# A change to a kernel

A Trainium2 kernel in raw Bass. Each change is traced through the code before it is run; then its result is given, and at the end why.

## The inputs

From the reference program:

~~~python
D_MODEL = 1024
BATCH = 1
SEQ = 128
DEPTH = 1
DEC_BATCH = 1
DEC_SEQ = 256
PAST_LEN = 128
GRID_W = 64
HEAD_DIM = 64
ATTN_HEADS = 8
KV_HEADS = 2
GQA_GROUP = ATTN_HEADS // KV_HEADS
ATTN_WIDTH = ATTN_HEADS * HEAD_DIM
KV_WIDTH = KV_HEADS * HEAD_DIM
ATTN_IN = ATTN_WIDTH + 2 * KV_WIDTH
ATTN_SCALE = HEAD_DIM ** -0.5
Q_BLOCK = 128
ROPE_THETA = 10000.0
ROPE_HALF = HEAD_DIM // 2
ROPE_FREQS = ROPE_HALF // 2
RWKV_HEAD = 64
RWKV_HEADS = 8
RWKV_WIDTH = RWKV_HEADS * RWKV_HEAD
DECAY_RANK = 64
ICLR_RANK = 64
GATE_RANK = 128
RWKV_SIZES = (RWKV_WIDTH, RWKV_WIDTH, RWKV_WIDTH, DECAY_RANK, DECAY_RANK, ICLR_RANK, ICLR_RANK, GATE_RANK)
RWKV_IN = 3 * RWKV_WIDTH + 2 * DECAY_RANK + 2 * ICLR_RANK + GATE_RANK
D_IN = ATTN_IN + RWKV_IN
MIX_WIDTH = ATTN_WIDTH + RWKV_WIDTH
DECAY_SCALE = 0.606531
GN_EPS = 64e-5
N_EXPERTS = 64
TOP_K = 6
N_GROUPS = 8
TOPK_GROUPS = 4
EXPERT_FF = 256
SHARED_FF = 256
ROUTED_SCALE = 2.5
EPS = 1e-6
f32 = jnp.float32
~~~

The reference program's inputs, by name, type and shape:

~~~text
x_prompt: float32 [1, 128, 1024]
x_sample: float32 [1, 256, 1024]
c: float32 [1, 1024]
cache_k: float32 [1, 1, 128, 2, 64]
cache_v: float32 [1, 1, 128, 2, 64]
state_rwkv: float32 [1, 1, 2, 8, 64, 64]
c_ctx: float32 [1024]
w_ada: float32 [1, 1024, 6144]
b_ada: float32 [1, 6144]
g_pre_mix: float32 [1, 1024]
g_post_mix: float32 [1, 1024]
g_pre_ffn: float32 [1, 1024]
g_post_ffn: float32 [1, 1024]
w_in: float32 [1, 1024, 2688]
w_out: float32 [1, 1024, 1024]
q_gain: float32 [1, 64]
k_gain: float32 [1, 64]
mu_prev: float32 [1, 1920]
mu_next: float32 [1, 1920]
decay_w0: float32 [1, 2, 512]
decay_w2: float32 [1, 2, 64, 512]
iclr_a0: float32 [1, 2, 512]
iclr_a2: float32 [1, 2, 64, 512]
gate_g2: float32 [1, 128, 512]
k_k: float32 [1, 512]
k_a: float32 [1, 512]
r_k: float32 [1, 8, 64]
lnx_g: float32 [1, 512]
lnx_b: float32 [1, 512]
router_w: float32 [1, 1024, 64]
router_b: float32 [1, 64]
expert_wg: float32 [1, 64, 1024, 256]
expert_wu: float32 [1, 64, 1024, 256]
expert_wd: float32 [1, 64, 256, 1024]
shared_wg: float32 [1, 1024, 256]
shared_wu: float32 [1, 1024, 256]
shared_wd: float32 [1, 256, 1024]
~~~

## The kernel

This version passes the check below. Parts that the changes do not touch are left out, as marked.

~~~python
from contextlib import ExitStack
import numpy as np
import concourse.bass as bass
from concourse import mybir
F32 = mybir.dt.float32
I32 = mybir.dt.int32
U32 = mybir.dt.uint32
ALU = mybir.AluOpType
ACT = mybir.ActivationFunctionType
AX = mybir.AxisListType
P = 128
D = 1024
KC = D // P
TT = 3
T = TT * P
NQ = 4
AIN = 768
NCH = 4
NZ = 15
DECAY_SCALE = 0.606531
GN_EPS = 64e-5
EPS = 1e-6
LEVELS = (2, 4, 8, 16, 32, 64)
E_N = 64
TOP_K = 6
ROUTED_SCALE = 2.5
FF = 256
BIG = 1 << 20
NB = E_N // 4
OVER = P * E_N
C_GPRE, C_QG, C_KG, C_MP, C_MN, C_W0, C_A0, C_KK, C_KA, C_RK = 0, 8, 9, 10, 25, 40, 48, 56, 60, 64
C_N = 68
CONSTS = [("ident", P), ("blk", P), ("nm0", P), ("nm1", P), ("st0", P), ("st1", P), ("in0", P),
          ("in1", P), ("ones", P), ("hm0", 384), ("hm1", 384), ("bones", 2), ("nscale", 1),
          ("nbias", 1), ("eps", 1), ("gneps", 1)]
EARLY = [("cos", T), ("sin", T), ("rot", P), ("dup0", P), ("dup1", P), ("hsum", 9 * 18), ("hbc", 9 * P)]
def offsets(parts):
    out, at = {}, 0
    for name, n in parts:
        out[name] = (at, n)
        at += n
    return out, at
OFF_C, N_C = offsets(CONSTS)
OFF_E, N_E = offsets(EARLY)
# ... lines 45 to 95 left out
Z_ORDER = [10, 11, 12, 13, 14, 5, 6, 7, 8, 9, 0, 1, 2, 3, 4]
CHUNKS = [(AIN + 10 * P, 5), (AIN + 5 * P, 5), (AIN, 5), (0, 6)]
I_DI, I_ATT, I_V, I_END = 15, 31, 36, 37
BLOCKS = ((0, 1, 2), (0, 2, 1))
def rep(ap, n):
    return ap.unsqueeze(1).to_broadcast([ap.shape[0], n, ap.shape[1]])
def wide(ap, n):
    return ap.unsqueeze(2).to_broadcast([ap.shape[0], ap.shape[1], n])
def program(nc, A, O):
    ctx = ExitStack()
    with ctx:
        def sb(name, cols, dt=F32, parts=P):
            return ctx.enter_context(nc.sbuf_tensor(name, [parts, cols], dt))
        names = {}
        def sem(name):
            if name not in names:
                names[name] = ctx.enter_context(nc.semaphore(name))
            return names[name]
        ps = ctx.enter_context(nc.psum_tensor("ps", [P, 8, 512], F32))
# ... lines 115 to 117 left out
        modrow = sb("modrow", 2 * 512)
        adarow = sb("adarow", 2 * 1024)
        small = sb("small", 685)
        arena = sb("arena", 43312)
        def cst(n):
            o, w = OFF_C[n]
            return const[:, o:o + w]
        def erl(n):
            o, w = OFF_E[n]
            return early[:, o:o + w]
        def ar(at, n):
            return arena[:, at:at + n]
        def sm(at, n=1):
            return small[:, at:at + n]
        w2d, w2a, g2 = (early[:, N_E + 512 * i:N_E + 512 * i + 512] for i in range(3))
        res = early[:, 0:3 * D].rearrange("p (t n) -> p t n", t=TT)
        R3, R4 = 21552, 33840
# ... lines 135 to 141 left out
        X = [ar(1024 * d, 1024).rearrange("p (u t) -> p u t", u=8) for d in range(2)]
        LT = [ar(2048 + 1024 * d, 1024).rearrange("p (u t) -> p u t", u=8) for d in range(2)]
        Y = [ar(4096 + 1024 * d, 1024).rearrange("p (u t) -> p u t", u=8) for d in range(2)]
        MT = [ar(6144 + 1024 * d, 1024).rearrange("p (u t) -> p u t", u=8) for d in range(2)]
        RB = [ar(8192 + 1024 * d, 1024).rearrange("p (u t) -> p u t", u=8) for d in range(2)]
        RK = [ar(10240 + 1024 * d, 1024).rearrange("p (u t) -> p u t", u=8) for d in range(2)]
# ... lines 148 to 157 left out
        Sp = [ar(19504 + 512 * d, 512).rearrange("p (j t) -> p j t", j=4) for d in range(2)]
        bktok = [ar(s, 1024).rearrange("p (a t) -> p a t", a=8) for s in (20528, 16944)]
        rwT = ar(18480, 1536).rearrange("p (a t) -> p a t", a=4)
        ring = [ar(R3 + 4096 * i, 4096).rearrange("p (c n) -> p c n", c=KC) for i in range(3)]
        aM, bM, kM, rM = (ar(R3 + 3072 * i, 3072).rearrange("p (a t) -> p a t", a=8) for i in range(4))
        xin = ar(R4, 3072).rearrange("p (t n) -> p t n", t=3)
        zs = ar(R4, 5760).rearrange("p (a t) -> p a t", a=NZ)
        SD = [ar(R4 + 512 * d, 512).rearrange("p (j t) -> p j t", j=4) for d in range(2)]
# ... lines 166 to 177 left out
        MB = ar(4096, 6144).rearrange("p (a s n) -> p a s n", a=3, s=2)
        h2 = ar(12336, 3072).rearrange("p (t n) -> p t n", t=3)
        h2T = ar(15408, 3072).rearrange("p (c t) -> p c t", c=KC)
        wtmp = ar(R4 + 4096, 512)
        csil = sm(0, 16).rearrange("p (c s) -> p c s", s=2)
        cvec = sm(16, 16)
        mcol = sm(32, 32).rearrange("p (a s c) -> p a s c", a=2, s=2)
        Acol = sm(64, 16).rearrange("p (s c) -> p s c", s=2)
        ss, rstd = sm(80, 3), sm(83, 3)
# ... lines 187 to 195 left out
        zero = sm(684).to_broadcast([P, P])
        mod_d = nc.dram_tensor("mod_scratch", [2, 6 * D], F32).ap()
        h2_d = nc.dram_tensor("h2_scratch", [T, D], F32).ap()
# ... lines 199 to 201 left out
        def s13(u):
            return slot13[u].rearrange("p (c n) -> p c n", c=KC)
        def sd(u):
            return slotd[u].rearrange("p (c n) -> p c n", c=2)
# ... lines 206 to 239 left out
        def gate(u):
            return ix[u][:, 2:3].bitcast(F32)
        yk_d = nc.dram_tensor("expert_rows", [T * TOP_K, D], F32).ap()
        list_d = nc.dram_tensor("slot_lists", [T * E_N, 4], I32).ap()
        def cc(at, n=1):
            return col[:, at:at + n]
        win = A["w_in"].rearrange("(p c) n -> p c n", c=KC)
        wada = A["w_ada"].rearrange("(p c) n -> p c n", c=KC)
        w_chunk = [ar(chunk_at[i], KC * P * n).rearrange("p (c n) -> p c n", c=KC)
                   for i, (_, n) in enumerate(CHUNKS)]
        def by(eng, out, in0, in1):
            return eng.tensor_tensor(out.rearrange("p (b t) -> p b t", b=3), in0.rearrange("p (b t) -> p b t", b=3),
                                     in1, ALU.mult)
        block = ctx.enter_context(nc.Block())
        @block.sync
        def _(sp):
            sp.dma_start(cvec, A["cvec"]).then_inc(sem("d_cvec"), 16)
            def ada(n):
                if n >= 3:
                    sp.wait_ge(sem("ada_ps"), n - 2)
                if n >= 2:
                    sp.wait_ge(sem("mod_ev"), n - 1)
                sp.dma_start(ring[n % 3], wada[:, :, n * 512:(n + 1) * 512]).then_inc(sem(f"d_ada{n % 3}"), 16)
                sp.dma_start(adarow[0:2, (n % 2) * 1024:(n % 2 + 1) * 1024],
                             A["adarows"][n, :].partition_broadcast(2)).then_inc(sem(f"d_ada{n % 3}"), 16)
            def chunk(i):
                c0, n = CHUNKS[i]
                sp.dma_start(w_chunk[i], win[:, :, c0:c0 + n * P]).then_inc(sem(f"d_win{i}"), 16)
            ada(0)
            ada(1)
            for t in range(TT):
                sp.dma_start(xin[:, t, :], A["x"][t * P:(t + 1) * P, :]).then_inc(sem("d_x"), 16)
            sp.dma_start(const[:, :], A["c_main"]).then_inc(sem("d_const"), 16)
            sp.dma_start(col[:, :], A["cols"]).then_inc(sem("d_const"), 16)
            for n in range(2, 8):
                ada(n)
            chunk(0)
            sp.dma_start(early[:, 0:N_E], A["c_early"]).then_inc(sem("d_early"), 16)
            sp.dma_start(w2d, A["decay_w2"]).then_inc(sem("d_early"), 16)
# ... lines 279 to 281 left out
            sp.dma_start(cv, A["cache_v"]).then_inc(sem("d_early"), 16)
            for i in range(1, 4):
                chunk(i)
            for n in range(8, 12):
                ada(n)
            sp.wait_ge(sem("kown"), 1)
            sp.dma_start(O["cache_k"], kown).then_inc(sem("d_out"), 16)
            sp.wait_ge(sem("z_act"), I_END)
            sp.dma_start(O["cache_v"], vown[:, 0, :]).then_inc(sem("d_out"), 16)
            sp.wait_ge(sem("zero"), 5)
            for d in range(2):
                for h in range(2):
# ... lines 294 to 298 left out
            for i, n in enumerate(("lnx_g", "lnx_b")):
                sp.dma_start(lnx[:, i, :], A[n].partition_broadcast(P)).then_inc(sem("d_lnx"), 16)
            for d in range(2):
                sp.wait_ge(sem("st_out"), d + 1)
# ... lines 303 to 308 left out
            sp.dma_start(woR, wo[:, 4:8, :]).then_inc(sem("d_wo"), 16)
            sp.wait_ge(sem("o_ps"), 6)
            sp.dma_start(woA, wo[:, 0:4, :]).then_inc(sem("d_wo"), 16)
            for a, sec in enumerate((2, 4, 3)):
                for s in range(2):
                    sp.dma_start(MB[:, a, s, :], mod_d[s, sec * D:(sec + 1) * D].partition_broadcast(P)
                                 ).then_inc(sem("d_mb"), 16)
# ... lines 316 to 323 left out
            sp.dma_start(rec.rearrange("p k w -> p (k w)"), A["c_rec"]).then_inc(sem("d_route"), 16)
            sp.dma_start(rbias, A["router_b"].partition_broadcast(P)).then_inc(sem("d_route"), 16)
            for t in range(TT):
                sp.wait_ge(sem("h2"), t + 1)
                sp.dma_start(h2_d[t * P:(t + 1) * P, :], h2[:, t, :]).then_inc(sem("d_h2"), 16)
            def load_expert(u, e, it):
                sp.dma_start(slot13[u], A["w13"][e]).then_inc(sem(f"d_we{u}"), 16)
                sp.dma_start(slotd[u], A["wd"][e]).then_inc(sem(f"d_we{u}"), 16)
# ... lines 332 to 349 left out
                        sp.wait_ge(sem("over"), (e + b * E_N + 1) * 11)
# ... lines 351 to 366 left out
        @block.gpsimd
        def _(pool):
            pool.memset(sm(684), 0.0).then_inc(sem("zero"), 1)
            def store_mod(n):
                pool.wait_ge(sem("mod_ev"), n + 1)
                pool.dma_start(mod_d[:, n * 512:(n + 1) * 512],
                               modrow[0:2, (n % 2) * 512:(n % 2 + 1) * 512]).then_inc(sem(f"mod_st{n % 2}"), 16)
            for n in range(4):
                store_mod(n)
            pool.wait_ge(sem("mod_st0"), 32)
            pool.wait_ge(sem("mod_st1"), 32)
            for a in range(2):
                for s in range(2):
                    pool.dma_start(mcol[:, a, s, :], mod_d[s, a * D:(a + 1) * D].rearrange("(p c) -> p c", c=KC)
                                   ).then_inc(sem("d_mcol"), 16)
            for n in range(4, 12):
                store_mod(n)
            pool.wait_ge(sem("ei"), 1)
            pool.wait_ge(sem("hb_ev"), 9)
            pool.wait_ge(sem("rope"), 6)
            for dj in range(8):
                ins = pool.tensor_tensor(bM[:, dj, :], aic[:, dj, :], kkb[:, dj % 4, :], ALU.mult)
            ins.then_inc(sem("zero"), 1)
            pool.wait_ge(sem("zero"), 2)
            for d in range(2):
                for j in range(4):
# ... lines 393 to 396 left out
                    ins = by(pool, rM[:, dj, :], zs[:, j, :], e[:, :, 1:P + 1] if d == 0 else iv[:, :, 0:P])
            ins.then_inc(sem("zero"), 1)
            pool.wait_ge(sem("prep"), 4)
            pool.wait_ge(sem("bon_ev"), 1)
            pool.wait_ge(sem("zero"), 3)
            for d in range(2):
                pool.memset(SD[d], 0.0).then_inc(sem("zero"), 1)
            pool.wait_ge(sem("mod_st0"), 96)
            pool.wait_ge(sem("mod_st1"), 96)
            pool.dma_start(list_d, A["c_list"]).then_inc(sem("d_list"), 16)
            pool.wait_ge(sem("sh_up"), 1)
            pool.tensor_tensor(hid[0], sgl[0], sgl[1], ALU.mult).then_inc(sem("sh_hid"), 1)
# ... lines 409 to 416 left out
            for b in range(4):
                pool.memset(xg[b], 0.0).then_inc(sem("zero"), 1)
            pool.wait_ge(sem("d_list"), 16 * (TT * TOP_K + 1))
            pool.dma_start(lists, list_d.rearrange("(b p e) w -> p b e w", b=3, p=P)).then_inc(sem("d_list"), 16)
            pool.wait_ge(sem("d_list"), 16 * (TT * TOP_K + 2))
            pool.wait_ge(sem("d_h2"), 48)
            pool.wait_ge(sem("zero"), 9)
            n_ix = sem("ix")
            last_token, last_row = pool.to_reg(T - 1), pool.to_reg(T * TOP_K - 1)
# ... lines 426 to 438 left out
            def rows(u, e, it, first):
                if not first:
                    pool.wait_ge(sem(f"d_sc{u}"), 16 * it)
                    pool.sem_inc(sem("go"), 1)
                pool.tensor_copy(ix[u], lists[:, 0, bass.ds(e, 1), :].rearrange("p e w -> p (e w)")).then_inc(n_ix, 1)
            def scatter(u, e):
                pool.wait_ge(sem("d_list"), 16 * (TT * TOP_K + 2))
                pool.wait_ge(n_ix, e * 2 + 4)
                pool.wait_ge(sem("yv"), e + 1)
                pool.wait_ge(sem("ya"), e + 1)
                pool.sem_inc(sem("go"), 1)
                pool.indirect_dma_start(out=yk_d, out_offset=bass.IndirectOffsetOnAxis(ap=ix[u][:, 0:1], axis=0),
                                        in_=yb[u % 2], in_offset=None, bounds_check=last_row,
                                        oob_is_err=False).then_inc(sem(f"d_sc{u}"), 16)
# ... lines 453 to 482 left out
                                         ).then_inc(sem("over"), 1)
                        pool.wait_ge(sem("d_h2"), 48)
                        pool.wait_ge(sem("over"), n * 11 + 1)
# ... lines 486 to 490 left out
                        pool.wait_ge(sem("over"), n * 11 + 10)
# ... lines 492 to 496 left out
                        pool.sem_inc(sem("over"), 1)
            pool.sem_inc(sem("scat"), 1)
        @block.scalar
        def _(act):
            n_own = [0]
            def own(ins):
                n_own[0] += 1
                ins.then_inc(sem("act_own"), 1)
                act.wait_ge(sem("act_own"), n_own[0])
            act.wait_ge(sem("d_cvec"), 16)
            act.activation(csil.rearrange("p c s -> p (c s)"), cvec, ACT.Silu).then_inc(sem("csil"), 1)
            act.wait_ge(sem("d_x"), 48)
            for t in range(TT):
                if t:
# ... lines 511 to 514 left out
            act.wait_ge(sem("d_const"), 32)
            act.activation(rstd, ss, ACT.Sqrt, scale=1.0 / D, bias=cst("eps")).then_inc(sem("rt"), 1)
            act.wait_ge(sem("acol"), 1)
            for t in range(TT):
                act.wait_ge(sem("xt_ps"), 2 * t + 2)
# ... lines 520 to 524 left out
            def z(i):
                act.wait_ge(sem("z_ps"), i + 1)
                b = ps[:, 2 + i % 6, 0:T]
                if i < I_DI:
                    j = Z_ORDER[i]
                    act.wait_ge(sem("c1"), 1)
                    ins = act.activation(zs[:, j, :], b, ACT.Copy, scale=c1[:, j:j + 1])
                elif i < I_ATT:
                    a, dj = divmod(i - I_DI, 8)
                    ins = act.activation((wdec, aic)[a][:, dj, :], b, ACT.Sigmoid, bias=cc((C_W0, C_A0)[a] + dj))
                elif i < I_V:
                    ins = act.activation(raw[:, i - I_ATT, :], b, ACT.Copy)
                else:
                    ins = act.activation(vown.rearrange("p a t -> p (a t)"), b, ACT.Copy)
                ins.then_inc(sem("z_act"), 1)
# ... lines 540 to 544 left out
            for i in range(10, I_ATT):
                z(i)
            act.wait_ge(sem("z_act"), I_ATT)
            act.activation(wdec.rearrange("p a t -> p (a t)"), wdec.rearrange("p a t -> p (a t)"), ACT.Exp,
                           scale=-DECAY_SCALE).then_inc(sem("decay"), 1)
# ... lines 550 to 559 left out
            act.activation(rs18, ps[0:18, 0, 0:T], ACT.Sqrt, scale=cst("nscale")[0:18, :],
                           bias=cst("nbias")[0:18, :]).then_inc(sem("nrm"), 1)
            act.wait_ge(sem("ko_ps"), 1)
            act.activation(kown, ps[:, 7, 0:P], ACT.Copy).then_inc(sem("kown"), 1)
# ... lines 564 to 671 left out
            def silu(u, e):
                act.wait_ge(sem("gu_ps"), e + 1)
                if not (isinstance(e, int) and e < 2):
                    act.wait_ge(sem("hid"), e - 1)
                act.activation(sgl[u % 2], ps[:, 2 + u % 2, 0:FF], ACT.Silu).then_inc(sem("sg"), 1)
            def tokens_t(u, e):
                act.wait_ge(sem("xt2"), e + 1)
                if not (isinstance(e, int) and e < 2):
                    act.wait_ge(sem("gu_ps"), e - 1)
                act.activation(xgT[u % 2][:, 4:8, :].rearrange("p c t -> p (c t)"), ps[:, 1, :], ACT.Copy
                               ).then_inc(sem("xta"), 1)
            def out_half(u, e, it):
                act.wait_ge(sem("dn_ps"), e + 1)
                act.wait_ge(sem("ix"), e * 2 + 4)
                if not (isinstance(e, int) and e < 2):
                    act.wait_ge(sem(f"d_sc{(u + 2) % 4}"), 16 * (it + (1 if u >= 2 else 0)))
                act.activation(yb[u % 2][:, 512:1024], ps[:, 6, :], ACT.Copy, scale=gate(u)).then_inc(sem("ya"), 1)
            def hidden_t(u, e):
                act.wait_ge(sem("at2"), e + 1)
                if not (isinstance(e, int) and e < 2):
                    act.wait_ge(sem("dn_ps"), e - 1)
                act.activation(hidT[u % 2].rearrange("p c t -> p (c t)"), ps[:, 4, 0:2 * P], ACT.Copy
                               ).then_inc(sem("hta"), 1)
            def expert(u, e, it, last=False):
                silu(u, e)
                if not last:
                    tokens_t((u + 1) % 4, e + 1)
                if not (isinstance(e, int) and e == 0):
                    out_half((u + 3) % 4, e - 1, it - (1 if u == 0 else 0))
                hidden_t(u, e)
# ... lines 702 to 712 left out
            with act.If(flag > 0):
                for b in range(2):
                    with act.Fori(0, E_N) as e:
                        n = e + b * E_N
                        act.wait_ge(sem("over"), n * 11 + 2)
                        act.activation(xgT[0].rearrange("p c t -> p (c t)"),
                                       ps[:, 0:2, :].rearrange("p a n -> p (a n)"), ACT.Copy).then_inc(sem("over"), 1)
                        act.wait_ge(sem("over"), n * 11 + 4)
                        act.activation(sgl[0], ps[:, 2, 0:FF], ACT.Silu).then_inc(sem("over"), 1)
                        act.wait_ge(sem("over"), n * 11 + 7)
                        act.activation(hidT[0].rearrange("p c t -> p (c t)"), ps[:, 4, 0:2 * P], ACT.Copy
                                       ).then_inc(sem("over"), 1)
                        act.wait_ge(sem("over"), n * 11 + 9)
                        act.activation(yb[0], ps[:, 5:7, :].rearrange("p a n -> p (a n)"), ACT.Copy, scale=gate(0)
                                       ).then_inc(sem("over"), 1)
# ... lines 728 to 735 left out
        def _(dve):
            n_own = [0]
            def own(ins):
                n_own[0] += 1
                ins.then_inc(sem("dve_own"), 1)
                dve.wait_ge(sem("dve_own"), n_own[0])
            told = {}
            def tell(ins, name):
                told[name] = told.get(name, 0) + 1
                ins.then_inc(sem(name), 1)
                dve.wait_ge(sem(name), told[name])
            def mod(n):
                sec = n // 2
                dve.wait_ge(sem("ada_ps"), n + 1)
                dve.wait_ge(sem(f"d_ada{n % 3}"), 32 * (n // 3 + 1))
                if n >= 2:
                    dve.wait_ge(sem(f"mod_st{n % 2}"), 16 * (n // 2))
                out = modrow[0:2, (n % 2) * 512:(n % 2 + 1) * 512]
                b = adarow[0:2, (n % 2) * 1024:(n % 2) * 1024 + 512]
                g = adarow[0:2, (n % 2) * 1024 + 512:(n % 2) * 1024 + 1024]
                if sec in (0, 1, 3):
                    tell(dve.tensor_tensor(out, ps[0:2, n % 2, :], b, ALU.add), "mod_ev")
                else:
                    own(dve.tensor_tensor(out, ps[0:2, n % 2, :], b, ALU.add))
                    tell(dve.scalar_tensor_tensor(out=out, in0=out, scalar=1.0 if sec == 4 else 0.0, in1=g,
                                                  op0=ALU.add, op1=ALU.mult), "mod_ev")
            mod(0)
            mod(1)
            dve.wait_ge(sem("rt"), 1)
            own(dve.reciprocal(rstd, rstd))
            for t in range(TT):
                tell(dve.tensor_scalar(xin[:, t, :], xin[:, t, :], rstd[:, t:t + 1], None, ALU.mult), "xn")
            own(dve.tensor_tensor(c1, cc(C_MP, 15), cc(C_MN, 15), ALU.add))
            tell(dve.tensor_scalar(c1, c1, -1.0, 1.0, ALU.mult, ALU.add), "c1")
            own(dve.tensor_scalar(ka1, cc(C_KA, 4), -1.0, 1.0, ALU.mult, ALU.add))
            for n in range(2, 8):
                mod(n)
            dve.wait_ge(sem("d_mcol"), 64)
            for s in range(2):
                ins = dve.scalar_tensor_tensor(out=Acol[:, s, :], in0=mcol[:, 1, s, :], scalar=1.0,
                                               in1=cc(C_GPRE, 8), op0=ALU.add, op1=ALU.mult)
            tell(ins, "acol")
            for t in range(TT):
                dve.wait_ge(sem("xt_ps"), 2 * t + 1)
# ... lines 780 to 784 left out
            def shift(i):
                j = Z_ORDER[i]
                b = ps[:, 2 + i % 6, :]
                dve.wait_ge(sem("z_act"), i + 1)
                for m, off in ((C_MP, -1), (C_MN, 1)):
                    for lo, hi in ((0, P), (P, T)):
                        a, e = (lo + 1, hi) if off < 0 else (lo, hi - 1)
                        ins = dve.scalar_tensor_tensor(out=zs[:, j, a:e], in0=b[:, a + off:e + off],
                                                       scalar=cc(m + j), in1=zs[:, j, a:e],
                                                       op0=ALU.mult, op1=ALU.add)
                        if (m, lo) == (C_MN, P):
                            tell(ins, "z_dve")
                        else:
                            own(ins)
            for i in range(15):
                shift(i)
            mod(8)
            mod(9)
            dve.wait_ge(sem("decay"), 1)
            dve.wait_ge(sem("zero"), 1)
            for d in range(2):
                for j in range(4):
# ... lines 807 to 816 left out
                    own(dve.tensor_copy(scS[:, 3 * dj:3 * dj + 3], first))
                    own(dve.tensor_copy(scE[:, 3 * dj:3 * dj + 3], last))
            dve.sem_inc(sem("ei"), 1)
            mod(10)
            mod(11)
            dve.wait_ge(sem("nrm"), 2)
            dve.reciprocal(rs18, rs18).then_inc(sem("nrm"), 1)
            for j in range(9):
# ... lines 825 to 844 left out
            def prep(j):
                for d in range(2):
                    dj = 4 * d + j
                    a, e, iv = aic[:, dj, :], Ebuf[:, dj], Ibuf[:, dj]
                    own(dve.tensor_scalar(tmp[d], a, cc(C_KA + j), ka1[:, j:j + 1], ALU.mult, ALU.add))
                    own(dve.tensor_tensor(tmp[d], tmp[d], zs[:, 4 + j, :], ALU.mult))
                    e0, i1 = e[:, :, 0:P], iv[:, :, 1:P + 1]
                    own(by(dve, kM[:, dj, :], tmp[d], i1 if d == 0 else e0))
                own(dve.tensor_tensor(tmp[0], tmp[0], tmp[1], ALU.add))
                tell(dve.scalar_tensor_tensor(out=zs[:, 4 + j, :], in0=tmp[0], scalar=cc(C_RK + j),
                                              in1=zs[:, j, :], op0=ALU.mult, op1=ALU.mult), "prep")
# ... lines 856 to 961 left out
            dve.wait_ge(sem("d_mb"), 144)
# ... lines 963 to 1030 left out
            own(dve.tensor_reduce(flagc[0:1, :], ps[0:1, 1, 0:P], AX.X, ALU.max))
            dve.tensor_scalar(flagi, flagc[0:1, :], float(OVER), None, ALU.is_ge).then_inc(sem("route"), 1)
            def hidden(u, e):
                dve.wait_ge(sem("sg"), e + 1)
                if not (isinstance(e, int) and e < 2):
                    dve.wait_ge(sem("at2"), e - 1)
                dve.tensor_tensor(hid[u % 2], sgl[u % 2], ps[:, 2 + u % 2, FF:2 * FF], ALU.mult
                                  ).then_inc(sem("hid"), 1)
            def tokens_t(u, e):
                dve.wait_ge(sem("xt2"), e + 1)
                if not (isinstance(e, int) and e < 2):
                    dve.wait_ge(sem("gu_ps"), e - 1)
                dve.tensor_copy(xgT[u % 2][:, 0:4, :].rearrange("p c t -> p (c t)"), ps[:, 0, :]
                                ).then_inc(sem("xtv"), 1)
            def out_half(u, e, it):
                dve.wait_ge(sem("dn_ps"), e + 1)
                dve.wait_ge(sem("ix"), e * 2 + 4)
                if not (isinstance(e, int) and e < 2):
                    dve.wait_ge(sem(f"d_sc{(u + 2) % 4}"), 16 * (it + (1 if u >= 2 else 0)))
                dve.tensor_scalar(yb[u % 2][:, 0:512], ps[:, 5, :], gate(u), None, ALU.mult).then_inc(sem("yv"), 1)
            def expert(u, e, it, last=False):
                hidden(u, e)
                if not last:
                    tokens_t((u + 1) % 4, e + 1)
                if not (isinstance(e, int) and e == 0):
                    out_half((u + 3) % 4, e - 1, it - (1 if u == 0 else 0))
# ... lines 1057 to 1072 left out
                        dve.wait_ge(sem("over"), n * 11 + 5)
                        dve.tensor_tensor(hid[0], sgl[0], ps[:, 2, FF:2 * FF], ALU.mult).then_inc(sem("over"), 1)
            def total(t):
                for k in range(TOP_K):
                    dve.wait_ge(sem(f"d_yk{t}{2 * k // TOP_K}"), 16)
                    ins = dve.tensor_tensor(ysh[:, t, :], ysh[:, t, :], yk[t][:, k * D:(k + 1) * D], ALU.add)
                    own(ins) if k < TOP_K - 1 else tell(ins, "moe")
            def final(t):
                s = min(t, 1)
                dve.wait_ge(sem("xrt"), TT + t + 1)
                own(dve.reciprocal(rx[:, t:t + 1], rx[:, t:t + 1]))
                own(dve.scalar_tensor_tensor(out=ysh[:, t, :], in0=ysh[:, t, :], scalar=rx[:, t:t + 1],
                                             in1=Gf[:, s, :], op0=ALU.mult, op1=ALU.mult))
                tell(dve.tensor_tensor(res[:, t, :], res[:, t, :], ysh[:, t, :], ALU.add), "fin")
# ... lines 1087 to 1094 left out
        def _(pe):
            ident = cst("ident")
            def mm(out, lhsT, rhs, start=True, stop=True):
                return pe.matmul(out, lhsT, rhs, start=start, stop=stop, skip_group_check=True)
            def tr(out, in_, n=P):
                return pe.transpose(out, in_, ident[0:n, 0:n])
            def ada(n):
                if n == 0:
                    pe.wait_ge(sem("csil"), 1)
                pe.wait_ge(sem(f"d_ada{n % 3}"), 32 * (n // 3 + 1))
                if n >= 2:
                    pe.wait_ge(sem("mod_ev"), n - 1)
                for c in range(KC):
                    ins = mm(ps[0:2, n % 2, :], csil[:, c, :], ring[n % 3][:, c, :], c == 0, c == KC - 1)
                ins.then_inc(sem("ada_ps"), 1)
            def z(i):
                b = ps[:, 2 + i % 6, :]
                if i >= 6:
                    pe.wait_ge(sem("z_act"), i - 5)
                    if i - 6 < NZ:
                        pe.wait_ge(sem("z_dve"), i - 5)
                if i < I_DI or I_ATT <= i < I_V:
                    if i < I_DI:
                        ch, n = divmod(i, 5)
                        if ch == 0:
                            n = i
                    else:
                        ch, n = 3, i - I_ATT
                    pe.wait_ge(sem(f"d_win{ch}"), 16)
                    for c in range(KC):
                        ins = mm(b[:, 0:T], w_chunk[ch][:, c, n * P:(n + 1) * P], hT[:, c, :], c == 0, c == KC - 1)
                elif i < I_ATT:
                    a, dj = divmod(i - I_DI, 8)
                    d, j = divmod(dj, 4)
                    pe.wait_ge(sem("d_early"), 96)
                    pe.wait_ge(sem("lowr"), 1)
                    r = slice(64 * d, 64 * d + 64)
                    ins = mm(b[:, 0:T], (w2d, w2a)[a][r, j * P:(j + 1) * P], zs[r, 12 + a, :])
                else:
                    for t in range(TT):
                        for c in range(KC):
                            ins = mm(b[:, t * P:(t + 1) * P], hT[:, c, t * P:(t + 1) * P],
                                     w_chunk[3][:, c, 5 * P:6 * P], c == 0, c == KC - 1)
                ins.then_inc(sem("z_ps"), 1)
            for n in range(8):
                ada(n)
            pe.wait_ge(sem("d_const"), 32)
            for t in range(TT):
                pe.wait_ge(sem("xn"), t + 1)
# ... lines 1144 to 1146 left out
                        k = 4 * hf + c
                        ins = tr(ps[:, 2 + 2 * t + hf, c * P:(c + 1) * P], xin[:, t, k:D:KC])
                    ins.then_inc(sem("xt_ps"), 1)
            pe.wait_ge(sem("ht_dve"), 3)
            pe.wait_ge(sem("ht_act"), 3)
            for i in range(I_ATT):
                z(i)
            ada(8)
            ada(9)
            for i in range(I_ATT, I_END):
                z(i)
            ada(10)
            ada(11)
            pe.wait_ge(sem("sq"), 9)
            pe.wait_ge(sem("mod_ev"), 12)
            hsum = erl("hsum").rearrange("p (j m) -> p j m", j=9)
            hbc = erl("hbc").rearrange("p (j m) -> p j m", j=9)
            for j in range(9):
# ... lines 1165 to 1168 left out
            for j in range(9):
                if j >= 6:
                    pe.wait_ge(sem("hb_ev"), j - 5)
                mm(ps[:, 2 + j % 6, 0:T], hbc[0:18, j, :], rs18).then_inc(sem("hb_ps"), 1)
            for j in range(5):
                pe.wait_ge(sem("hb_ev"), j + 1)
                if j >= 2:
                    pe.wait_ge(sem("rp_ev"), j - 1)
                mm(ps[:, j % 2, 0:T], erl("rot"), raw[:, j, :]).then_inc(sem("rp_ps"), 1)
            pe.wait_ge(sem("hb_ev"), 9)
            for t in range(TT):
# ... lines 1180 to 1183 left out
            tr(ps[:, 7, 0:P], raw[:, 4, 0:P])
            tr(ps[:, 7, P:2 * P], ck).then_inc(sem("ko_ps"), 1)
            pe.wait_ge(sem("rope"), 6)
            pe.wait_ge(sem("kown"), 2)
            for kv in range(2):
                mm(ps[:, 2 + kv, :], erl(f"dup{kv}"), kall).then_inc(sem("dup_ps"), 1)
            for t in range(TT):
                pe.wait_ge(sem("vt_ev"), t + 1)
                mm(ps[:, 4 + t, :], zs[:, 14, t * P:(t + 1) * P], g2).then_inc(sem("vt_ps"), 1)
            pe.wait_ge(sem("dup_ev"), 2)
            pe.wait_ge(sem("rp_ev"), 5)
# ... lines 1195 to 1226 left out
            pe.wait_ge(sem("prep"), 4)
            pe.wait_ge(sem("zero"), 3)
            pe.wait_ge(sem("at_ev"), 6)
            for p in range(3):
# ... lines 1231 to 1299 left out
                    pe.wait_ge(sem("sp"), 2)
# ... lines 1301 to 1346 left out
            def project(t, half):
                src, w = ((attnT, woA), (rwT, woR))[half]
                for hf in range(2):
                    for c in range(4):
                        ins = mm(ps[:, 2 * t + hf, :], src[:, c, t * P:(t + 1) * P],
                                 w[:, c, hf * 512:(hf + 1) * 512], half == 0 and c == 0, half == 1 and c == 3)
                return ins
# ... lines 1354 to 1363 left out
            def logits(t):
                pe.wait_ge(sem("ht2_ev"), 2 * t + 2)
                for c in range(KC):
                    ins = mm(ps[:, 0, t * E_N:(t + 1) * E_N], h2T[:, c, t * P:(t + 1) * P], rwv[:, c, :],
                             c == 0, c == KC - 1)
                return ins
            def transposed(t):
                pe.wait_ge(sem("h2"), t + 1)
                for hf in range(2):
                    if t:
                        pe.wait_ge(sem("ht2_ev"), 2 * (t - 1) + hf + 1)
                    for c in range(4):
                        ins = tr(ps[:, 6 + hf, c * P:(c + 1) * P], h2[:, t, 4 * hf + c:D:KC])
                    ins.then_inc(sem("ht2_ps"), 1)
            def up(bank, xT, w, name):
                for c in range(KC):
                    ins = mm(ps[:, bank, :], xT[:, c, :], w[:, c, :], c == 0, c == KC - 1)
                ins.then_inc(sem(name), 1)
            def hid_t(bank, h, name):
                for c in range(2):
                    ins = tr(ps[:, bank, c * P:(c + 1) * P], h[:, c:FF:2])
                ins.then_inc(sem(name), 1)
            def down(bank, hT_, w, name):
                for hf in range(2):
                    for c in range(2):
                        ins = mm(ps[:, bank + hf, :], hT_[:, c, :], w[:, c, hf * 512:(hf + 1) * 512], c == 0, c == 1)
                ins.then_inc(sem(name), 1)
            def positions():
                pe.wait_ge(sem("route"), 3)
                for t in range(TT):
                    b = ps[:, 1, t * E_N:(t + 1) * E_N]
                    ins = mm(b, cst("st0"), emask[:, t, :], True, t == 0)
                    for s in range(t):
                        ins = mm(b, cst("ones"), emask[:, s, :], False, s == t - 1)
                ins.then_inc(sem("route"), 1)
# ... lines 1399 to 1424 left out
            pe.wait_ge(sem("route"), 6)
            tr(ps[0:1, 1, 0:P], flagc).then_inc(sem("route"), 1)
            pe.wait_ge(sem("route"), 8)
            pe.wait_ge(sem("sh_y"), TT)
            def tokens_t(u, e, it):
                pe.wait_ge(sem(f"d_xg{u}"), 16 * (it + 1))
                if not (isinstance(e, int) and e == 0):
                    pe.wait_ge(sem("xtv"), e)
                    pe.wait_ge(sem("xta"), e)
                for c in range(KC):
                    ins = tr(ps[:, c // 4, (c % 4) * P:(c % 4 + 1) * P], xg[u][:, c:D:KC])
                ins.then_inc(sem("xt2"), 1)
# ... lines 1437 to 1449 left out
            def finish(u, e, it):
                pe.wait_ge(sem("hta"), e + 1)
                if not (isinstance(e, int) and e == 0):
                    pe.wait_ge(sem("yv"), e)
                    pe.wait_ge(sem("ya"), e)
                down(5, hidT[u % 2], sd(u), "dn_ps")
# ... lines 1456 to 1475 left out
                        ins.then_inc(sem("over"), 1)
                        pe.wait_ge(sem("over"), n * 11 + 3)
                        pe.wait_ge(sem("d_ov"), (n + 1) * 32)
                        up(2, xgT[0], s13(0), "over")
                        pe.wait_ge(sem("over"), n * 11 + 6)
                        hid_t(4, hid[0], "over")
                        pe.wait_ge(sem("over"), n * 11 + 8)
                        down(5, hidT[0], sd(0), "over")
def host_layout(inputs):
    f = {k: np.ascontiguousarray(np.asarray(v)) for k, v in inputs.items()}
    main, early = constant_arrays()
    def tiles(v, n):
        return v.reshape(n, P).T
# ... lines 1489 to 1496 left out
        tiles(f["k_k"][0], 4), tiles(f["k_a"][0], 4), tiles(f["r_k"][0], 4)], 1)
    zero = np.zeros(D, np.float32)
    gains = np.stack([zero, zero, f["g_post_mix"][0], zero, f["g_pre_ffn"][0], f["g_post_ffn"][0]])
    a["adarows"] = np.stack([f["b_ada"][0].reshape(12, 512), gains.reshape(12, 512)], 1).reshape(12, 1024)
    a["w_ada"], a["w_in"], a["w_out"] = f["w_ada"][0], f["w_in"][0], f["w_out"][0]
    a["decay_w2"] = f["decay_w2"][0].reshape(P, 512)
    a["iclr_a2"] = f["iclr_a2"][0].reshape(P, 512)
    a["gate_g2"] = f["gate_g2"][0]
# ... lines 1505 to 1514 left out
    a["c_iota"] = np.tile(np.arange(E_N, dtype=np.float32), (P, 1))
# ... lines 1516 to 1520 left out
    a["c_list"] = np.tile(np.array([BIG, BIG, 0, 0], np.int32), (T * E_N, 1))
    return {k: np.ascontiguousarray(v) for k, v in a.items()}
OUTS = [("y", (T, D)), ("cache_k", (P, P)), ("cache_v", (P, P)), ("state", (2, 2, 64, 4, 64))]
def kernel(**inputs):
# ... lines 1525 to 1527 left out
    arrays, ins, outs = {}, {}, {}
    for name, a in host_layout(inputs).items():
        arrays[f"in_{name}"] = a
        ins[name] = nc.dram_tensor(f"in_{name}", a.shape, mybir.dt.from_np(a.dtype), kind="ExternalInput").ap()
    for name, shape in OUTS:
        outs[name] = nc.dram_tensor(f"out_{name}", shape, F32, kind="ExternalOutput").ap()
# ... lines 1534 to 1540 left out
~~~

## The check

Each version is built for the chip and then run in the instruction-level simulator with its race detector on. The run must end, and the outputs must be finite and agree with the reference within bounds. A version can fail by a data race, a semaphore race, a deadlock, NaN or inf, wrong values, a read of memory that it has not written, or a refusal by the build. The simulator fills memory that was never written with NaN and refuses most reads of bytes that still belong to an earlier tile.

## Change 1, to the kernel above

~~~diff
--- before.py
+++ after.py
@@ -158,7 +158,10 @@
         Sp = [ar(19504 + 512 * d, 512).rearrange("p (j t) -> p j t", j=4) for d in range(2)]
         bktok = [ar(s, 1024).rearrange("p (a t) -> p a t", a=8) for s in (20528, 16944)]
         rwT = ar(18480, 1536).rearrange("p (a t) -> p a t", a=4)
-        ring = [ar(R3 + 4096 * i, 4096).rearrange("p (c n) -> p c n", c=KC) for i in range(3)]
+        NRING = 6
+        ring = [ar(R3 + 2048 * i, 2048) for i in range(NRING)]
+        mod_a, ada_a = ar(R4 + 3072, 512), ar(R4 + 3584, 512)
+        plus = sm(0)
         aM, bM, kM, rM = (ar(R3 + 3072 * i, 3072).rearrange("p (a t) -> p a t", a=8) for i in range(4))
         xin = ar(R4, 3072).rearrange("p (t n) -> p t n", t=3)
         zs = ar(R4, 5760).rearrange("p (a t) -> p a t", a=NZ)
@@ -179,8 +182,8 @@
         h2 = ar(12336, 3072).rearrange("p (t n) -> p t n", t=3)
         h2T = ar(15408, 3072).rearrange("p (c t) -> p c t", c=KC)
         wtmp = ar(R4 + 4096, 512)
-        csil = sm(0, 16).rearrange("p (c s) -> p c s", s=2)
-        cvec = sm(16, 16)
+        csil = sm(300, 256).rearrange("p (c m) -> p c m", m=32)
+        cvec = sm(16, 16).rearrange("p (c s) -> p c s", s=2)
         mcol = sm(32, 32).rearrange("p (a s c) -> p a s c", a=2, s=2)
         Acol = sm(64, 16).rearrange("p (s c) -> p s c", s=2)
         ss, rstd = sm(80, 3), sm(83, 3)
@@ -244,7 +247,6 @@
         def cc(at, n=1):
             return col[:, at:at + n]
         win = A["w_in"].rearrange("(p c) n -> p c n", c=KC)
-        wada = A["w_ada"].rearrange("(p c) n -> p c n", c=KC)
         w_chunk = [ar(chunk_at[i], KC * P * n).rearrange("p (c n) -> p c n", c=KC)
                    for i, (_, n) in enumerate(CHUNKS)]
         def by(eng, out, in0, in1):
@@ -253,26 +255,23 @@
         block = ctx.enter_context(nc.Block())
         @block.sync
         def _(sp):
-            sp.dma_start(cvec, A["cvec"]).then_inc(sem("d_cvec"), 16)
-            def ada(n):
-                if n >= 3:
-                    sp.wait_ge(sem("ada_ps"), n - 2)
-                if n >= 2:
-                    sp.wait_ge(sem("mod_ev"), n - 1)
-                sp.dma_start(ring[n % 3], wada[:, :, n * 512:(n + 1) * 512]).then_inc(sem(f"d_ada{n % 3}"), 16)
-                sp.dma_start(adarow[0:2, (n % 2) * 1024:(n % 2 + 1) * 1024],
-                             A["adarows"][n, :].partition_broadcast(2)).then_inc(sem(f"d_ada{n % 3}"), 16)
+            sp.dma_start(sm(16, 16), A["cvec"]).then_inc(sem("d_cvec"), 16)
+            def ada(k):
+                if k >= NRING:
+                    sp.wait_ge(sem("ada_in"), k - NRING + 1)
+                sp.dma_start(ring[k % NRING], A["w_ada"][k]).then_inc(sem(f"d_ada{k % NRING}"), 16)
             def chunk(i):
                 c0, n = CHUNKS[i]
                 sp.dma_start(w_chunk[i], win[:, :, c0:c0 + n * P]).then_inc(sem(f"d_win{i}"), 16)
-            ada(0)
-            ada(1)
             for t in range(TT):
                 sp.dma_start(xin[:, t, :], A["x"][t * P:(t + 1) * P, :]).then_inc(sem("d_x"), 16)
+            for k in range(3):
+                ada(k)
             sp.dma_start(const[:, :], A["c_main"]).then_inc(sem("d_const"), 16)
             sp.dma_start(col[:, :], A["cols"]).then_inc(sem("d_const"), 16)
-            for n in range(2, 8):
-                ada(n)
+            sp.dma_start(ada_a, A["ada_a"]).then_inc(sem("d_rows"), 16)
+            for k in range(3, KC):
+                ada(k)
             chunk(0)
             sp.dma_start(early[:, 0:N_E], A["c_early"]).then_inc(sem("d_early"), 16)
             sp.dma_start(w2d, A["decay_w2"]).then_inc(sem("d_early"), 16)
@@ -282,8 +281,11 @@
             sp.dma_start(cv, A["cache_v"]).then_inc(sem("d_early"), 16)
             for i in range(1, 4):
                 chunk(i)
-            for n in range(8, 12):
-                ada(n)
+            for g in range(2):
+                sp.dma_start(adarow[:, g * 1024:(g + 1) * 1024], A["adarows"][g]).then_inc(sem("d_rows"), 16)
+            sp.dma_start(plus, A["ada_plus"]).then_inc(sem("d_rows"), 16)
+            for k in range(KC, 3 * KC):
+                ada(k)
             sp.wait_ge(sem("kown"), 1)
             sp.dma_start(O["cache_k"], kown).then_inc(sem("d_out"), 16)
             sp.wait_ge(sem("z_act"), I_END)
@@ -309,6 +311,7 @@
             sp.dma_start(woR, wo[:, 4:8, :]).then_inc(sem("d_wo"), 16)
             sp.wait_ge(sem("o_ps"), 6)
             sp.dma_start(woA, wo[:, 0:4, :]).then_inc(sem("d_wo"), 16)
+            sp.wait_ge(sem("mod_st"), 128)
             for a, sec in enumerate((2, 4, 3)):
                 for s in range(2):
                     sp.dma_start(MB[:, a, s, :], mod_d[s, sec * D:(sec + 1) * D].partition_broadcast(P)
@@ -367,20 +370,15 @@
         @block.gpsimd
         def _(pool):
             pool.memset(sm(684), 0.0).then_inc(sem("zero"), 1)
-            def store_mod(n):
-                pool.wait_ge(sem("mod_ev"), n + 1)
-                pool.dma_start(mod_d[:, n * 512:(n + 1) * 512],
-                               modrow[0:2, (n % 2) * 512:(n % 2 + 1) * 512]).then_inc(sem(f"mod_st{n % 2}"), 16)
-            for n in range(4):
-                store_mod(n)
-            pool.wait_ge(sem("mod_st0"), 32)
-            pool.wait_ge(sem("mod_st1"), 32)
-            for a in range(2):
-                for s in range(2):
-                    pool.dma_start(mcol[:, a, s, :], mod_d[s, a * D:(a + 1) * D].rearrange("(p c) -> p c", c=KC)
-                                   ).then_inc(sem("d_mcol"), 16)
-            for n in range(4, 12):
-                store_mod(n)
+            pool.memset(csil.rearrange("p c m -> p (c m)"), 0.0).then_inc(sem("csil"), 1)
+            def store_mod(g):
+                pool.wait_ge(sem("mod_ev"), g)
+                for i in range(4):
+                    n = 4 * g + i
+                    pool.dma_start(mod_d[:, n * 512:(n + 1) * 512],
+                                   modrow[32 * i:32 * i + 2, (g - 1) * 512:g * 512]).then_inc(sem("mod_st"), 16)
+            store_mod(1)
+            store_mod(2)
             pool.wait_ge(sem("ei"), 1)
             pool.wait_ge(sem("hb_ev"), 9)
             pool.wait_ge(sem("rope"), 6)
@@ -401,8 +399,7 @@
             pool.wait_ge(sem("zero"), 3)
             for d in range(2):
                 pool.memset(SD[d], 0.0).then_inc(sem("zero"), 1)
-            pool.wait_ge(sem("mod_st0"), 96)
-            pool.wait_ge(sem("mod_st1"), 96)
+            pool.wait_ge(sem("mod_st"), 128)
             pool.dma_start(list_d, A["c_list"]).then_inc(sem("d_list"), 16)
             pool.wait_ge(sem("sh_up"), 1)
             pool.tensor_tensor(hid[0], sgl[0], sgl[1], ALU.mult).then_inc(sem("sh_hid"), 1)
@@ -504,7 +501,8 @@
                 ins.then_inc(sem("act_own"), 1)
                 act.wait_ge(sem("act_own"), n_own[0])
             act.wait_ge(sem("d_cvec"), 16)
-            act.activation(csil.rearrange("p c s -> p (c s)"), cvec, ACT.Silu).then_inc(sem("csil"), 1)
+            act.wait_ge(sem("csil"), 1)
+            act.activation(csil[:, :, 0:2], cvec, ACT.Silu).then_inc(sem("csil"), 1)
             act.wait_ge(sem("d_x"), 48)
             for t in range(TT):
                 if t:
@@ -744,23 +742,17 @@
                 told[name] = told.get(name, 0) + 1
                 ins.then_inc(sem(name), 1)
                 dve.wait_ge(sem(name), told[name])
-            def mod(n):
-                sec = n // 2
-                dve.wait_ge(sem("ada_ps"), n + 1)
-                dve.wait_ge(sem(f"d_ada{n % 3}"), 32 * (n // 3 + 1))
-                if n >= 2:
-                    dve.wait_ge(sem(f"mod_st{n % 2}"), 16 * (n // 2))
-                out = modrow[0:2, (n % 2) * 512:(n % 2 + 1) * 512]
-                b = adarow[0:2, (n % 2) * 1024:(n % 2) * 1024 + 512]
-                g = adarow[0:2, (n % 2) * 1024 + 512:(n % 2) * 1024 + 1024]
-                if sec in (0, 1, 3):
-                    tell(dve.tensor_tensor(out, ps[0:2, n % 2, :], b, ALU.add), "mod_ev")
+            def mod(g):
+                dve.wait_ge(sem("ada_in"), KC * (g + 1))
+                out = modrow[:, (g - 1) * 512:g * 512]
+                b = adarow[:, (g - 1) * 1024:(g - 1) * 1024 + 512]
+                m = adarow[:, (g - 1) * 1024 + 512:g * 1024]
+                if g == 1:
+                    own(dve.tensor_tensor(out, ps[:, 0, :], b, ALU.add))
                 else:
-                    own(dve.tensor_tensor(out, ps[0:2, n % 2, :], b, ALU.add))
-                    tell(dve.scalar_tensor_tensor(out=out, in0=out, scalar=1.0 if sec == 4 else 0.0, in1=g,
-                                                  op0=ALU.add, op1=ALU.mult), "mod_ev")
-            mod(0)
-            mod(1)
+                    own(dve.scalar_tensor_tensor(out=out, in0=ps[:, 1, :], scalar=plus, in1=b, op0=ALU.add,
+                                                 op1=ALU.add))
+                tell(dve.tensor_tensor(out, out, m, ALU.mult), "mod_ev")
             dve.wait_ge(sem("rt"), 1)
             own(dve.reciprocal(rstd, rstd))
             for t in range(TT):
@@ -768,12 +760,16 @@
             own(dve.tensor_tensor(c1, cc(C_MP, 15), cc(C_MN, 15), ALU.add))
             tell(dve.tensor_scalar(c1, c1, -1.0, 1.0, ALU.mult, ALU.add), "c1")
             own(dve.tensor_scalar(ka1, cc(C_KA, 4), -1.0, 1.0, ALU.mult, ALU.add))
-            for n in range(2, 8):
-                mod(n)
-            dve.wait_ge(sem("d_mcol"), 64)
+            dve.wait_ge(sem("d_rows"), 64)
+            dve.wait_ge(sem("ada_in"), KC)
+            tell(dve.tensor_tensor(mod_a, ps[:, 0, :], ada_a, ALU.add), "moda")
+            dve.wait_ge(sem("modt"), 1)
+            mt = ps[:, 1, :].rearrange("p (k a h r) -> p r a h k", k=4, a=2, h=2)
+            g4 = cc(C_GPRE, 8).rearrange("p (h k) -> p h k", h=2)
             for s in range(2):
-                ins = dve.scalar_tensor_tensor(out=Acol[:, s, :], in0=mcol[:, 1, s, :], scalar=1.0,
-                                               in1=cc(C_GPRE, 8), op0=ALU.add, op1=ALU.mult)
+                dve.tensor_copy(mcol[:, 0, s, :].rearrange("p (h k) -> p h k", h=2), mt[:, s, 0])
+                ins = dve.scalar_tensor_tensor(out=Acol[:, s, :].rearrange("p (h k) -> p h k", h=2), in0=mt[:, s, 1],
+                                               scalar=1.0, in1=g4, op0=ALU.add, op1=ALU.mult)
             tell(ins, "acol")
             for t in range(TT):
                 dve.wait_ge(sem("xt_ps"), 2 * t + 1)
@@ -798,8 +794,8 @@
                             own(ins)
             for i in range(15):
                 shift(i)
-            mod(8)
-            mod(9)
+                if i == 12:
+                    mod(1)
             dve.wait_ge(sem("decay"), 1)
             dve.wait_ge(sem("zero"), 1)
             for d in range(2):
@@ -817,8 +813,7 @@
                     own(dve.tensor_copy(scS[:, 3 * dj:3 * dj + 3], first))
                     own(dve.tensor_copy(scE[:, 3 * dj:3 * dj + 3], last))
             dve.sem_inc(sem("ei"), 1)
-            mod(10)
-            mod(11)
+            mod(2)
             dve.wait_ge(sem("nrm"), 2)
             dve.reciprocal(rs18, rs18).then_inc(sem("nrm"), 1)
             for j in range(9):
@@ -1098,15 +1093,20 @@
                 return pe.matmul(out, lhsT, rhs, start=start, stop=stop, skip_group_check=True)
             def tr(out, in_, n=P):
                 return pe.transpose(out, in_, ident[0:n, 0:n])
-            def ada(n):
-                if n == 0:
-                    pe.wait_ge(sem("csil"), 1)
-                pe.wait_ge(sem(f"d_ada{n % 3}"), 32 * (n // 3 + 1))
-                if n >= 2:
-                    pe.wait_ge(sem("mod_ev"), n - 1)
-                for c in range(KC):
-                    ins = mm(ps[0:2, n % 2, :], csil[:, c, :], ring[n % 3][:, c, :], c == 0, c == KC - 1)
-                ins.then_inc(sem("ada_ps"), 1)
+            def ada(k):
+                g, c = divmod(k, KC)
+                if k == 0:
+                    pe.wait_ge(sem("csil"), 2)
+                pe.wait_ge(sem(f"d_ada{k % NRING}"), 16 * (k // NRING + 1))
+                if k == KC:
+                    pe.wait_ge(sem("moda"), 1)
+                if k == 2 * KC:
+                    pe.wait_ge(sem("acol"), 1)
+                bank = (0, 0, 1)[g]
+                for i in range(4):
+                    ins = mm(ps[32 * i:32 * i + 32, bank, :], csil[:, c, :], ring[k % NRING][:, i * 512:(i + 1) * 512],
+                             c == 0, c == KC - 1)
+                ins.then_inc(sem("ada_in"), 1)
             def z(i):
                 b = ps[:, 2 + i % 6, :]
                 if i >= 6:
@@ -1136,8 +1136,8 @@
                             ins = mm(b[:, t * P:(t + 1) * P], hT[:, c, t * P:(t + 1) * P],
                                      w_chunk[3][:, c, 5 * P:6 * P], c == 0, c == KC - 1)
                 ins.then_inc(sem("z_ps"), 1)
-            for n in range(8):
-                ada(n)
+            for k in range(KC):
+                ada(k)
             pe.wait_ge(sem("d_const"), 32)
             for t in range(TT):
                 pe.wait_ge(sem("xn"), t + 1)
@@ -1147,18 +1147,23 @@
                         k = 4 * hf + c
                         ins = tr(ps[:, 2 + 2 * t + hf, c * P:(c + 1) * P], xin[:, t, k:D:KC])
                     ins.then_inc(sem("xt_ps"), 1)
+            pe.wait_ge(sem("moda"), 1)
+            for k in range(4):
+                ins = tr(ps[:, 1, k * P:(k + 1) * P], mod_a[:, k * P:(k + 1) * P])
+            ins.then_inc(sem("modt"), 1)
             pe.wait_ge(sem("ht_dve"), 3)
             pe.wait_ge(sem("ht_act"), 3)
             for i in range(I_ATT):
                 z(i)
-            ada(8)
-            ada(9)
+                if 3 <= i < 11:
+                    ada(KC + i - 3)
             for i in range(I_ATT, I_END):
                 z(i)
-            ada(10)
-            ada(11)
+                ada(2 * KC + i - I_ATT)
+            ada(3 * KC - 2)
+            ada(3 * KC - 1)
             pe.wait_ge(sem("sq"), 9)
-            pe.wait_ge(sem("mod_ev"), 12)
+            pe.wait_ge(sem("mod_ev"), 2)
             hsum = erl("hsum").rearrange("p (j m) -> p j m", j=9)
             hbc = erl("hbc").rearrange("p (j m) -> p j m", j=9)
             for j in range(9):
@@ -1497,8 +1502,19 @@
         tiles(f["k_k"][0], 4), tiles(f["k_a"][0], 4), tiles(f["r_k"][0], 4)], 1)
     zero = np.zeros(D, np.float32)
     gains = np.stack([zero, zero, f["g_post_mix"][0], zero, f["g_pre_ffn"][0], f["g_post_ffn"][0]])
-    a["adarows"] = np.stack([f["b_ada"][0].reshape(12, 512), gains.reshape(12, 512)], 1).reshape(12, 1024)
-    a["w_ada"], a["w_in"], a["w_out"] = f["w_ada"][0], f["w_in"][0], f["w_out"][0]
+    one = np.ones(D, np.float32)
+    gains = np.stack([zero, zero, f["g_post_mix"][0], one, f["g_pre_ffn"][0], f["g_post_ffn"][0]])
+    def quarters(v):
+        return np.repeat(v.reshape(-1, 4, 1, 512), 32, 2).reshape(-1, P, 512)
+    def by_column(v):
+        return v.reshape(-1, 2, P, 2, 4).transpose(0, 1, 3, 4, 2).reshape(v.shape)
+    bias = f["b_ada"][0].reshape(3, 2 * D)
+    a["ada_a"] = quarters(by_column(bias[0:1]))[0]
+    a["adarows"] = np.concatenate([quarters(bias[1:]), quarters(gains.reshape(3, 2 * D)[1:])], 2)
+    a["ada_plus"] = (np.arange(P) < 64).astype(np.float32)[:, None]
+    wa = f["w_ada"][0].reshape(P, KC, 3, 2 * D).transpose(2, 1, 0, 3).copy()
+    wa[0] = by_column(wa[0].reshape(-1, 2 * D)).reshape(wa[0].shape)
+    a["w_ada"], a["w_in"], a["w_out"] = wa.reshape(3 * KC, P, 2 * D), f["w_in"][0], f["w_out"][0]
     a["decay_w2"] = f["decay_w2"][0].reshape(P, 512)
     a["iclr_a2"] = f["iclr_a2"][0].reshape(P, 512)
     a["gate_g2"] = f["gate_g2"][0]
~~~

### Trace

1. Hunks in order.
- Views: `ring` becomes six [P,2048] slots; `mod_a` and `ada_a` at R4+3072 and R4+3584; `plus = sm(0)`; `csil` moves to sm(300,256) as [P,8,32]; `cvec` becomes 3-D; `wada` goes.
- sync: `ada(k)` loads `A["w_ada"][k]`, gated by `ada_in`; four `d_rows` DMAs; a `mod_st` wait before MB.
- gpsimd: memset of `csil`; `store_mod(1)` and `store_mod(2)` from rows 32i; the mcol DMAs go.
- scalar: a wait on `csil`, and Silu into `csil[:, :, 0:2]`.
- vector: `mod(g)` for g=1,2; `mod_a`; mcol and Acol read from transposed bank 1.
- tensor: `ada(k)` at four column positions, banks 0, 0, 1; four transposes into bank 1; ada interleaved with z.
- host: `ada_a`, `adarows`, `ada_plus`, `w_ada` re-laid.

2. Extents. The ring is 6*2048 = 12288 columns, 21552 to 33840 = R4, exactly the old 3*4096. `mod_a` is R4+3072..3583 and `ada_a` R4+3584..4095. `xin` ends at R4+3072, so neither meets it. No allocation grows.

3. Does `zs` overwrite them too early? zs[j] starts at R4+384j, so j=8,9,10 overlap. The first z has `Z_ORDER[0]`=10, R4+3840..4223, which starts inside `ada_a`. ACT writes it after `z_ps` 1. PE issues z(0) after `pe.wait_ge(sem("moda"), 1)` (the vector read of `ada_a` is done) and after its four transposes of `mod_a`. Matmuls complete in program order, so `z_ps` 1 covers both reads. Closed.

4. csil. Pool memsets 256 columns and increments to 1; ACT waits 1, writes 2 columns of each 32, increments to 2; PE at k=0 waits 2. All 32 stationary columns are therefore defined, and output rows 2..31 of each quadrant are zero products. Who else owns sm(300..555)? Those view lines are left out. The last csil read is ada(23), before `pe.wait_ge(sem("sq"), 9)`; any view written behind the sums after that point is ordered. `plus` takes the first column of the old csil range, whose old contents are gone.

5. Ring and semaphores. k=0..5 go without a wait; k=6 waits `ada_in` 1 (ada(0) done), k=15 waits 10 (ada(9), same slot 3), k=23 waits 18 (ada(17), same slot 5). PE for k=6 waits `d_ada0` 32, for k=15 `d_ada3` 48, for k=23 `d_ada5` 64. The next DMA in a slot is issued only after its reader finished, so two never share a semaphore in flight. `d_rows` has four DMAs and one wait of 64, their full total.

6. Does that wait of 64 deadlock? Two adarow DMAs and `plus` come after chunks 1..3 on SP. Before them SP waits only for `ada_in` 1 and 2, at k=6 and 7, which need csil and the first slots. The three left-out DMA lines fit the `d_early` total of 96: six loads, three of them printed. Vector is delayed, not stuck.

7. Is there a cycle around acol? Vector issues xn for all three tiles, then `moda`, which needs ada(7). PE does ada(0..7), xt, then waits `moda`, transposes and raises `modt`; vector raises `acol`. xt uses banks 2+2t+hf, 2 to 7, each once, so no evacuation is needed there; part of that loop is left out.

8. z interleaving. ada(8..15) follow z(3..10). `mod(1)` comes after shift(12) and waits `ada_in` 16. z(10) needs `z_dve` 5, supplied by shift(4). Later z(18) needs `z_dve` 13, raised by shift(12) before mod(1); z(20) needs 15, raised after mod(1). ada(16..21) follow z(31..36), then 22 and 23. SP's last wait, 18, is met by ada(17) after z(32). No circle forms.

9. PSUM. Bank 0: ada(0..7), vector read under `moda`; PE waits that at k=8. The second bank-0 group is read under `ada_in` 16, with no other bank-0 write until after `mod_ev` 2. Bank 1: transposes, vector reads ending in `acol`; PE waits that at k=16, and `mod(2)` waits 24. The z banks are 2..7. Four open groups share a bank, each with M=32 at partition 0, 32, 64 or 96: the Trainium skill's PSUM page says first_mm clears bits per bank and written quadrant, so they are independent. Every output is 512 fp32, one bank.

10. Is the column mapping right? `by_column` takes original column a*1024+8p+4h+k to a*1024+h*512+k*128+p. Quarter i=2a+h puts it in row 32i+s at column 128k+p. Transposed, bank 1 holds it at partition p, column 128k+64a+32h+s, which is `(k a h r)` with r=s. It lands at mcol column 4h+k, matching the old `(p c)` reading. The bias goes through the same permutation, and `quarters` repeats each across 32 rows. Weight row p*8+c goes to slot c, matching csil.

11. Gains. g=1 covers n=4..7, sections 2 and 3: (v+b)*g_post_mix and (v+b)*1, as before. g=2 covers sections 4 and 5: `plus` is 1 for partitions below 64, i=0,1, which is section 4: (v+1+b)*g; section 5 is (v+b)*g. `modrow[32*i:32*i+2]` goes to n=4g+i. Sections 0 and 1 of `mod_d` are no longer stored; the printed reader, MB, uses 2, 4, 3. `mcol[:, 1]` is no longer written, and its printed reader became `mt[:, s, 1]`. Uses in left-out lines cannot be read.

12. Removed waits. The old `mod_st0/1` waits guarded modrow reuse; g=1 and g=2 now use separate halves. MB reads after `mod_st` 128, all eight stores. The `mod_ev` total is 2, and its waiters agree. The mcol copies have no increment of their own, but VectorE is strict FIFO and Acol's later instruction carries `acol`, waited by the vector engine itself too. `mod`'s in-place second step follows `own`.

13. Do ring slots stay live over another buffer? All six slots hold weights until ada(23), while the old slot 0 was last read by ada(9), before z(31). `bM` at R3+3072 is written after `hb_ev` 9, behind ada(23). Whether `raw`, written from z(31) on, sits in R3..R3+4095 is in left-out view lines.

14. Operands: vector takes one PSUM input per instruction (`ps` with SBUF `b`, `mt` with `g4`); pool touches SBUF only; DMAs touch SBUF and DRAM. Shapes [P,2,4] and [P,8,2] agree.

15. No fault follows from the printed lines. The riskiest new accesses are `mod_a`/`ada_a` under `zs`, closed by the `moda` wait and PE order before z(0). The remaining doubt is placement in left-out views. The forecast is a pass.

Verdict before the run: it passes the check (chance of passing: 82 in 100).

### Result

The version passed the check. It also gave the right result on a Trainium2 chip.

## Why change 1 passed

A near version failed with a data race:

~~~text
RaceCondition: Single-core race (core 0)
READ(mod_scratch) without proper synchronization with prior op WRITE(mod_scratch) that updates mod_st to 16, but this READ only waited on mod_st >= 0. Both are SDMA packets (numbered per (queue, engine) ring, over the whole run, in the order their producers registered them): prior is packets on SWDGE queue 0 (qPoolDynamic) engines 0,1,2,3,4,5,6,7,8,9,10,11,12,13,14,15 (#0 on engine 0); current is packets on HWDGE queue of SP (qSPDynamicHW) engines 0,1,2,3,4,5,6,7,8,9,10,11,12,13,14,15 (#61 on engine 0): different DMA queues, and nothing but a waited semaphore orders packets across queues. Reme [cut]
[cut]
~~~

From that version to this one:

~~~diff
--- before.py
+++ after.py
@@ -312,4 +312,5 @@
             sp.wait_ge(sem("o_ps"), 6)
             sp.dma_start(woA, wo[:, 0:4, :]).then_inc(sem("d_wo"), 16)
+            sp.wait_ge(sem("mod_st"), 128)
             for a, sec in enumerate((2, 4, 3)):
                 for s in range(2):
~~~

The easiest place to break is the DRAM round trip through `mod_d`. Pool writes it in `store_mod`; SP reads it into `MB`.

Before the change SP had no printed wait on the stores there, but an indirect chain covered the sections read (2, 3, 4, stores n=4..9). The old vector `mod(10)` and `mod(11)` waited for 80 on `mod_st0` and `mod_st1`, the full count of stores 0 to 9. PE then waited `mod_ev` 12, and SP waited `o_ps` 6 behind PE.

The change gives each group its own half of `modrow`, so the vector engine no longer waits for any store. Now `mod_ev` 2 shows only that `modrow` is computed. `o_ps` 6 therefore does not show that the Pool DMAs have landed.

The new `sp.wait_ge(sem("mod_st"), 128)` restores the order: two calls of four stores at 16 each make 128, so all eight have landed. The near version differs only by lacking that line. Its message reports a READ of `mod_scratch` that "only waited on mod_st >= 0" against a WRITE that takes it to 16. The MB read is likely the one meant, being the first printed SP read after the missing wait.

The deciding rule is in the message: nothing but a waited semaphore orders packets across queues. The Trainium skill's DMA page says likewise. The near version on a chip: not run.

The trace in hindsight. The forecast was right. Step 12 decided it with "MB reads after `mod_st` 128, all eight stores", and that count holds. Its account of the removed waits is incomplete: they guarded `modrow` reuse and also ordered stores 4 to 9 before SP's reads. The last step therefore named `mod_a`/`ada_a` as the riskiest access and left this one out.

Step 13 is false in "All six slots hold weights until ada(23)". The last reads of slots 0 to 5 are ada(18) to ada(23) in turn, so slot 0 is done at ada(18), after z(33).

Steps 4, 6, 7, 11 and 13 touched left-out lines. The pass settles their doubts about overlaid views, remaining `mcol` readers and deadlock for this check. The separate chip run gave the right result.

To carry over. When a change drops waits that guarded a staging buffer's reuse, check whether they also ordered its DRAM stores before another queue's reads, and that the reading queue now waits for the full total of those stores.
